# A change to a kernel

A Trainium2 kernel in raw Bass. Each change is traced through the code before it is run; then its result is given, and at the end why.

## The inputs

From the reference program:

~~~python
D_MODEL = 1024
BATCH = 1
SEQ = 256
DEPTH = 1
HEAD_DIM = 64
DIL_GROUPS = ((128, 1), (512, 4), (2048, 16))
A_HEADS_PER_GROUP = 4
A_HEADS = A_HEADS_PER_GROUP * len(DIL_GROUPS)
A_OUT = A_HEADS_PER_GROUP * HEAD_DIM
B_HEADS = 4
B_V_DIM = 2 * HEAD_DIM
B_OUT = B_HEADS * B_V_DIM
C_HEADS = 4
C_OUT = C_HEADS * HEAD_DIM
IDX_HEADS = 8
IDX_DIM = 64
TOPK_MAX = 256
D_FF = 2816
NUM_BUCKETS = 32
MAX_DISTANCE = 2048
BIAS_HEADS = A_HEADS + B_HEADS + C_HEADS
Q_BLOCK = 128
RMS_EPS = 1e-6
A_QKV_COLS = 3 * A_HEADS * HEAD_DIM
B_QK_COLS = 4 * B_HEADS * HEAD_DIM
B_V_COLS = B_HEADS * B_V_DIM
C_COLS = C_HEADS * HEAD_DIM + 2 * HEAD_DIM
IDX_COLS = IDX_HEADS * IDX_DIM + IDX_DIM + IDX_HEADS
GATE_COLS = 3 * D_MODEL
N_IN = A_QKV_COLS + B_QK_COLS + B_V_COLS + C_COLS + IDX_COLS + GATE_COLS
CTX_LEN = 256
GRID_W = 64
HY_WIDTH = 512
HY_BANDS = 16
HY_EMB = 2 * HY_BANDS + 1
HY_FILTER_ORDER = 64
HY_DECAY_TARGET = 1e-2
HY_DECAY_SHORT = 0.3
HY_DECAY_LONG = 1.5
def setup_inputs(seed=0):
    out = dict(first_inputs(seed))
    for name, value in second_inputs(seed + 1).items():
        if name != "x":
            out[name + "_2"] = value
    return out
def setup_inputs(seed=0):
    import zlib
    import numpy as np
    out = dict(_drawn_inputs(seed))
    spreads = {}
    factors = {'diff_lambda': 3.464,
     'hy_conv_b_2': 3.187,
     'hy_ffn_b1_2': 4.201,
     'hy_ffn_b2_2': 2.736,
     'hy_freq_2': 7.518,
     'rw_ln_b_2': 7.163}
    for name, (base, spread) in spreads.items():
        noise = np.random.default_rng([zlib.crc32(name.encode()), seed]).standard_normal(out[name].shape)
        drawn = base * np.exp(spread * noise) if base else spread * noise
        out[name] = jnp.asarray(drawn.astype(out[name].dtype))
    for name, factor in factors.items():
        out[name] = (out[name] * factor).astype(out[name].dtype)
    return out
~~~

## The kernel

This version passes the check below. Parts that the changes do not touch are left out, as marked.

~~~python
import math
from contextlib import ExitStack
import concourse.bass as bass
import numpy as np
from concourse import mybir
P = 128
T = 256
TT = T // P
D = 1024
KC = D // P
D_FF = 2816
FC = D_FF // P
# ... lines 13 to 15 left out
A_HEADS, B_HEADS, C_HEADS, IDX_HEADS = 12, 4, 4, 8
# ... lines 17 to 34 left out
AX_X = mybir.AxisListType.X
AX_XY = mybir.AxisListType.XY
# ... lines 37 to 42 stand in the diff
    def mark(self, name):
        self.first[name] = len(self.src)
# ... lines 45 to 56 left out
VEC_A = ["ffn1_norm", "mix_norm", "ffn2_norm", "norm1_pre_2", "norm2_pre_2", "c_2", "c_ctx_2", "mod_b_2",
         "diff_out_norm", "qk_gain"]
VEC_A_ROWS = [8, 8, 8, 8, 8, 8, 8, 48, 1, 6]
# ... lines 60 to 62 left out
ROW_A = {n: sum(VEC_A_ROWS[:i]) for i, n in enumerate(VEC_A)}
# ... lines 64 to 66 left out
class Sems:
    def __init__(self, nc, ctx, phase):
        self.nc, self.ctx, self.phase, self.made = nc, ctx, phase, {}
        ctx.callback(self.clear)
# ... lines 71 to 78 left out
class Chain:
    def __init__(self, eng, sem):
        self.eng, self.sem, self.n = eng, sem, 0
# ... lines 82 to 92 left out
def load_tiles(g, sp, upto):
    st = g.stream
    while g.issued < min(upto, len(st.src)):
        i = g.issued
        if i >= R:
            sp.wait_ge(g.tiles_split, i - R + 1)
        n, src = st.src[i]
# ... lines 100 to 102 left out
        sp.dma_start(dst, src).then_inc(g.tile_loaded[i % R], 16)
        g.issued += 1
def wait_tile(g, eng, i):
    eng.wait_ge(g.tile_loaded[i % R], 16 * (i // R + 1))
# ... lines 107 to 130 stand in the diff
    for k, i in enumerate(tiles):
        split(i)
        if k >= 2:
            after(k - 2)
    for k in range(max(0, len(tiles) - 2), len(tiles)):
        after(k)
# ... lines 137 to 140 left out
def rms_transposed(g, nc, S, src, dst, gain, shift):
# ... lines 142 to 147 left out
    def dve(eng, ch):
# ... lines 149 to 152 left out
        for t in range(TT):
            nc.vector.tensor_scalar(xn[:, t], src[:, t], ss[:, 4 + t:5 + t], None, ALU.mult).then_inc(S["normed"], 1)
        for q in range(4):
# ... lines 156 to 164 left out
            ins.then_inc(S["xt"], 1)
# ... lines 166 to 179 left out
class Normed:
    def __init__(self, nc, g, S, src, xn, j):
        self.nc, self.g, self.S, self.src, self.xn, self.j = nc, g, S, src, xn, j
# ... lines 183 to 195 left out
    def pool(self, pool):
        pool.wait_ge(self.S["n_inverse"], 1)
        for t in range(TT):
            self.nc.gpsimd.tensor_scalar(self.xn[:, t], self.src[:, t], self.g.ss[:, 6 + t:7 + t], None, ALU.mult
                                         ).then_inc(self.S["normed"], 1)
# ... lines 201 to 219 left out
    def act_hi(self, act, q):
        act.wait_ge(self.S["n_scaled"], q + 1)
        self.nc.scalar.copy(self.place(0, q), self.g.xquarter[:]).then_inc(self.S["n_hi"], 1)
    def dve_lo(self, dve, q):
        dve.wait_ge(self.S["n_hi"], q + 1)
        self.nc.vector.tensor_tensor(self.place(1, q), self.g.xquarter[:], self.place(0, q).bitcast(F32), ALU.subtract
# ... lines 226 to 233 stand in the diff
        return (self.g.ps[:, 4 + q, k * P:k * P + P], self.gain[:, kk:kk + 1],
                self.pair[0][:, kk, P * t:P * t + P], self.pair[1][:, kk, P * t:P * t + P])
# ... lines 236 to 241 left out
    def pe_half(self, pe, half):
# ... lines 243 to 270 stand in the diff
        nc.vector.reciprocal(g.ss[:, 6:8], g.ss[:, 4:6]).then_inc(S["rstd"], 1)
def setup_phase(nc, g, I):
    with ExitStack() as ctx:
        S = Sems(nc, ctx, "setup")
# ... lines 275 to 279 left out
        lamv = ctx.enter_context(nc.sbuf_tensor("lam_rows", [P, 4 * HD + 8], F32))
        n_rows = 16 * (len(VEC_A) + len(VEC_B) + 1 + 6 + 2)
        block = ctx.enter_context(nc.Block(no_gpsimd_drain=True))
# ... lines 283 to 310 left out
        def _(sp):
            sp.dma_start(g.ident[:], I["k_ident"]).then_inc(S["ident"], 16)
            put_rows(sp, VEC_B, VEC_B_ROWS, ROW_B, 1)
            sp.dma_start(g.x[:], I["x"].rearrange("b (t p) d -> p (b t) d", p=P)).then_inc(S["x"], 16)
            load_tiles(g, sp, 2)
            load_tiles(g, sp, R)
            sp.dma_start(g.causal[:], I["k_causal"]).then_inc(g.bias_stored, 16)
            sp.wait_ge(S["x"], 16)
            sp.wait_ge(S["dbias"], 1)
            sp.dma_start(g.bias_dram, dbias[:]).then_inc(g.bias_stored, 16)
        @block.tensor
        def _(pe):
            pe.wait_ge(S["ident"], 16)
            pe.wait_ge(S["rows"], n_rows)
            nc.tensor.transpose(g.ps[:, 0, 0:NA], rows[0:NA, 0, :], g.ident[0:NA, 0:NA])
            for h in range(2):
                nc.tensor.transpose(g.ps[:, 3, 12 * h:12 * h + 12], paired(wide[:])[:, 0, h], g.ident[0:12, 0:12])
            nc.tensor.transpose(g.ps[:, 1, 0:NB], rows[0:NB, 1, :], g.ident[0:NB, 0:NB]).then_inc(S["cols"], 1)
            pe.wait_ge(S["buckets"], 48)
            nc.tensor.matmul(g.ps[0:BIAS_HEADS, 2, 0:DIST], buckets[:, 0:BIAS_HEADS], buckets[:, BIAS_HEADS:],
                             start=True, stop=True).then_inc(S["bias_ps"], 1)
        @block.vector
        def _(dve):
# ... lines 334 to 343 left out
            pair = lamv[:, 0:256].rearrange("p (a b e) -> p a b e", a=2, b=2)
            ch(nc.vector.tensor_tensor(pair[:, :, 0, :], pair[:, :, 0, :], pair[:, :, 1, :], ALU.mult))
            nc.vector.tensor_reduce(lamv[:, 256:258], pair[:, :, 0, :], AX_X, ALU.add).then_inc(S["lamsum"], 1)
            dve.wait_ge(S["lamexp"], 1)
# ... lines 348 to 353 stand in the diff
        side = beside(S, ctx, name) if beside else None
        late = [ctx.enter_context(nc.sbuf_tensor(f"{name}_late_{part}", [P, LATE, T], F32R)) for part in ("hi", "lo")]
# ... lines 356 to 369 stand in the diff
        def hidden(m):
# ... lines 371 to 375 left out
        def _(sp):
            if side:
                side.start_loads(sp)
                for k in range(2 * pairs):
                    load_tiles(g, sp, first + k + R + 1)
                    side.load(sp, k)
                side.load_context(sp)
            load_tiles(g, sp, down0 + pairs + R)
            if side:
                side.store(sp)
# ... lines 386 to 448 left out
        def _(pool):
            if side:
                side.pool_start(pool)
            pool.wait_ge(S["rstd_copied"], 1)
            for m in range(pairs):
                if side and m == 5:
                    side.pool(pool)
                pool.wait_ge(S["silu"], m + 1)
                nc.gpsimd.tensor_tensor(both(silu[:, m % 2]), both(silu[:, m % 2]), per_token(rstd), ALU.mult).then_inc(S["weighed"], 1)
            if side:
                side.normed.pool(pool)
# ... lines 460 to 494 left out
class Gates:
    def __init__(self, nc, g, S, pr, parts, i0, n):
        self.nc, self.g, self.S, self.pr, self.parts, self.i0, self.n = nc, g, S, pr, parts, i0, n
# ... lines 498 to 505 left out
        ring, (hi, lo) = self.weights(q)
# ... lines 507 to 512 left out
        ring, (hi, lo) = self.weights(q)
# ... lines 514 to 516 left out
    def pe(self, pe, q):
        pe.wait_ge(*self.sem_of("gate_lo", self.g.tiles_split, q))
# ... lines 519 to 528 left out
    def copy_out(self, act, m):
# ... lines 530 to 543 left out
def mixer_phase(nc, g):
    with ExitStack() as ctx:
        S = Sems(nc, ctx, "mix")
        def sb(name, shape):
            return ctx.enter_context(nc.sbuf_tensor(name, shape, F32))
        pr = sb("proj", [P, TT, N_IN])
        ps = g.ps
        in0 = g.stream.first["w_in"]
        n_all = g.stream.first["w_branch_a"] - in0
# ... lines 553 to 560 stand in the diff
            def _(sp):
                load_tiles(g, sp, in0 + n_in + R)
            @block.tensor
            def _(pe):
                entry.pe(pe)
                for k in range(n_in):
                    if k >= 4:
                        pe.wait_ge(S1["copied"], k - 3)
                    column_product(nc, g, pe, in0 + k, ps[:, k % 4, :], entry if k == 0 else None)
            def copy_out(k):
# ... lines 571 to 574 left out
            def _(act):
                entry.act(act)
                act.wait_ge(S1["rstd"], 1)
                def copy(k):
                    wait_used(g, act, in0 + k)
                    dst, src = copy_out(k)
                    for t in range(TT):
                        ins = nc.scalar.activation(dst[:, t], src[:, t], ACT.Copy, scale=g.ss[:, 6 + t:7 + t])
                    ins.then_inc(S1["copied"], 1)
                with_splits(lambda i: split_hi(nc, g, act, i) if i >= in0 + 2 else None, tiles, copy)
            @block.vector
            def _(dve):
                entry.dve(dve)
                for i in tiles[2:]:
                    split_lo(nc, g, dve, i)
        mixer_attention(nc, g, pr, in0 + n_in, n_all - n_in)
        mixer_out(nc, g, pr)
def mixer_attention(nc, g, pr, gate0, n_gates):
    with ExitStack() as ctx:
        S = Sems(nc, ctx, "att")
# ... lines 595 to 599 left out
        parts = [ctx.enter_context(nc.sbuf_tensor(f"gate_{part}", [P, 2, WT // 4], F32R)) for part in ("whi", "wlo")]
# ... lines 601 to 610 left out
            def _(sp):
                skew = bass.AP(tensor=g.bias_dram.tensor, offset=0, ap=[[1, P], [DIST, BIAS_HEADS], [1, T]])
                sp.wait_ge(g.bias_stored, 32)
                sp.dma_start(g.bias[:], skew).then_inc(S1["skewed"], 16)
                sp.dma_start(flip[:], g.I["k_flip"]).then_inc(S1["skewed"], 16)
                load_tiles(g, sp, gate0 + 2 + R)
# ... lines 617 to 656 left out
            def _(pool):
                gates.lo(pool, 0)
                gates.lo(pool, 1)
                pool.wait_ge(S1["inverse"], 1)
                for n in (1, 3, 5):
                    nc.gpsimd.tensor_tensor(*scaled(n), ALU.mult).then_inc(S1["unit1"], 1)
                    if n == 1:
                        gates.lo(pool, 2)
                        gates.lo(pool, 3)
                for w in range(4, 10):
                    gates.lo(pool, w)
# ... lines 668 to 734 left out
def index_scores(nc, g, pr, qt, score, gates):
    with ExitStack() as ctx:
        S = Sems(nc, ctx, "idx")
# ... lines 738 to 742 left out
        block = ctx.enter_context(nc.Block(no_gpsimd_drain=True))
        pairs = [(t, m) for t in range(TT) for m in range(IDX_HEADS // 2)]
        @block.sync
        def _(sp):
            load_tiles(g, sp, gates.i0 + 3 + R)
        @block.gpsimd
        def _(pool):
            for w in range(10, 14):
                gates.lo(pool, w)
        @block.tensor
        def _(pe):
            for i, (t, m) in enumerate(pairs):
                nk = causal_keys(t)[0]
                if i >= 2:
                    pe.wait_ge(S["relu"], i - 1)
                for u in range(2):
                    lo = HD * u
                    mm = nc.tensor.matmul(ps[:, 2 * (i % 2) + u, 0:nk], qt[lo:lo + HD, QI + m, P * t:P * t + P],
                                          qt[lo:lo + HD, QI + 4, 0:nk], start=True, stop=True)
                mm.then_inc(S["raw"], 1)
                if i in (1, 2, 5, 7):
                    gates.pe(pe, {1: 8, 2: 9, 5: 10, 7: 11}[i])
        @block.scalar
        def _(act):
            gates.copy_out(act, 1)
            for i, (t, m) in enumerate(pairs):
                nk = causal_keys(t)[0]
                if i in (3, 4, 7):
                    gates.hi(act, {3: 10, 4: 11, 7: 12}[i])
                act.wait_ge(S["raw"], i + 1)
                if i >= 2:
                    act.wait_ge(S["added"], 2 * (i - 1))
                b = 2 * (i % 2)
                nc.scalar.activation(relu[:, i % 2, :, 0:nk], ps[:, b:b + 2, 0:nk], ACT.Relu, scale=HD ** -0.5).then_inc(S["relu"], 1)
            gates.hi(act, 13)
# ... lines 778 to 797 left out
    src = sc if r == 0 else wk
# ... lines 799 to 818 left out
        S = Sems(nc, ctx, "sm")
# ... lines 820 to 830 left out
        block = ctx.enter_context(nc.Block(no_gpsimd_drain=True))
# ... lines 832 to 853 left out
        def _(sp):
            load_tiles(g, sp, gates.i0 + gates.n + R)
        @block.gpsimd
        def _(pool):
            for w in range(14, 4 * gates.n):
                gates.lo(pool, w)
# ... lines 860 to 1034 left out
def column_product(nc, g, pe, i, bank, entry=None):
# ... lines 1036 to 1051 left out
def turn_rows(nc, g, pe, S, src, dst_name, n, bank0=0):
# ... lines 1053 to 1066 left out
def turned_hi(nc, g, act, S, pair, dst_name, n, bank0=0):
    for q in range(TT * n // 4):
        act.wait_ge(S[dst_name + "_turned"], q + 1)
        nc.scalar.copy(*turned_place(g, pair[0], q, n, bank0)).then_inc(S[dst_name + "_hi"], 1)
def turned_lo(nc, g, dve, S, pair, dst_name, n, bank0=0):
    for q in range(TT * n // 4):
        dve.wait_ge(S[dst_name + "_hi"], q + 1)
        lo, src = turned_place(g, pair[1], q, n, bank0)
        hi = turned_place(g, pair[0], q, n, bank0)[0]
        nc.vector.tensor_tensor(lo, src, hi.bitcast(F32), ALU.subtract).then_inc(S[dst_name], 1)
def mixer_out(nc, g, pr):
    with ExitStack() as ctx:
        S = Sems(nc, ctx, "mo")
# ... lines 1080 to 1086 stand in the diff
        br0 = g.stream.first["w_branch_a"]
        out0 = g.stream.first["w_out"]
        a, c, b0, b1 = range(br0, br0 + 4)
        block = ctx.enter_context(nc.Block(no_gpsimd_drain=True))
        def turned_o(part, q):
            x = g.xt2[part][:, :, P * (q % 2):P * (q % 2) + P]
# ... lines 1093 to 1103 left out
        def _(sp):
            load_tiles(g, sp, out0 + 4 + R)
        @block.scalar
        def _(act):
            def hi_o(q):
# ... lines 1109 to 1112 left out
                else:
                    nc.scalar.copy(dst, from_).then_inc(S["ot_hi"], 1)
# ... lines 1115 to 1118 left out
            def hi_y(q):
                act.wait_ge(S["yt_turned"], q + 1)
                nc.scalar.copy(*turned_y(0, q)).then_inc(S["yt_hi"], 1)
# ... lines 1122 to 1136 left out
            split_hi(nc, g, act, out0)
            hi_y(0)
            hi_y(1)
            split_hi(nc, g, act, out0 + 1)
            hi_y(2)
# ... lines 1142 to 1147 stand in the diff
                pool.wait_ge(S["gated"], 3 + t)
                nc.gpsimd.tensor_tensor(y[:, t], y[:, t], tmp[:, t], ALU.add).then_inc(S["y_ac"], 1)
        @block.vector
        def _(dve):
            ch = Chain(dve, S["dve"])
            v = nc.vector
            def lo_o(q):
# ... lines 1155 to 1157 left out
                if q >= 2:
                    v.scalar_tensor_tensor(dst, from_, dnorm, hi, ALU.mult, ALU.subtract).then_inc(S["ot"], 1)
                else:
                    v.tensor_tensor(dst, from_, hi, ALU.subtract).then_inc(S["ot"], 1)
# ... lines 1162 to 1168 left out
            def lo_y(q):
                dve.wait_ge(S["yt_hi"], q + 1)
                dst, from_ = turned_y(1, q)
                v.tensor_tensor(dst, from_, turned_y(0, q)[0].bitcast(F32), ALU.subtract).then_inc(S["yt"], 1)
# ... lines 1173 to 1205 left out
            split_lo(nc, g, dve, out0 + 2)
            split_lo(nc, g, dve, out0 + 3)
            for t in range(TT):
                if t:
                    wait_used(g, dve, out0 + 3)
                else:
# ... lines 1212 to 1217 stand in the diff
                for n, k in enumerate(chunks):
# ... lines 1219 to 1258 left out
            part(out0 + 3, 0, 6, 4, False, True).then_inc(S["first_summed"], 1)
            part(out0 + 2, 1, 4, 4, False, False).then_inc(g.split_used, 1)
            part(out0 + 3, 1, 6, 4, False, True).then_inc(g.split_used, 1)
def token_product(nc, g, pe, lhs, i0, n_tiles, k0=0):
# ... lines 1263 to 1278 left out
def allocate(nc, ctx, g):
# ... lines 1280 to 1283 left out
    g.ring = sb("ring", [P, R, WT])
    g.ident, g.va, g.vb = sb("ident", [P, P]), sb("va", [P, NA]), sb("vb", [P, NB])
    g.ones, g.pairs = sb("ones", [P, T]), sb("pairs", [P, 2, 12])
    g.lam, g.ss = sb("lam", [P, 1]), sb("ss", [P, 8])
    g.x, g.xquarter = sb("x", [P, TT, D]), sb("xquarter", [P, 4, P])
    with ExitStack() as same:
        g.ex_first = same.enter_context(nc.sbuf_tensor("ex_first", [P, 2, WT], F32))
    g.xt2 = [ctx.enter_context(nc.sbuf_tensor(f"xt_{part}", [P, KC, T], F32R)) for part in ("hi", "lo")]
    g.tile_loaded = [ctx.enter_context(nc.semaphore(f"tile_loaded_{i}")) for i in range(R)]
# ... lines 1293 to 1298 stand in the diff
        st.mark(name)
        for c in range(0, D_FF, 256):
            for w in (gate, up):
                st.add(WT, w[:, c:c + 256].rearrange("(k p) n -> p k n", p=P))
# ... lines 1303 to 1309 left out
def first_block(nc, g, I, ctx, dump=None):
# ... lines 1311 to 1369 left out
class Modulation:
    steps = {k: 2 if k in (5, 8, 11, 14, 17) else 1 for k in range(2, 21)}
    TAPS, NORM, LAST, SPEC = 6, 12, 13, 14
    def __init__(self, nc, g, I, S, ctx, name):
        def sb(nm, shape, scope=ctx):
            return scope.enter_context(nc.sbuf_tensor(f"{name}_{nm}", shape, F32))
        self.nc, self.g, self.I, self.S, self.ps = nc, g, I, S, g.ps
# ... lines 1377 to 1387 left out
        self.normed = Normed(nc, g, S, self.cx, g.xn, 1)
# ... lines 1389 to 1398 left out
        I, S = self.I, self.S
        self.load_tile(sp, 0)
        for dst, src in ((self.feat[:], I["k_feat"]), (self.w1[:], I["hy_ffn_w1_2"][0]), (self.w2[:], I["hy_ffn_w2_2"][0]),
                         (self.w3[:], I["hy_ffn_w3_2"][0])):
# ... lines 1403 to 1405 left out
        for dst, src in ((self.fz[:], I["k_fz"].rearrange("(t p) n -> p t n", p=P)),
                         (self.decay[:], I["k_decay"].rearrange("(t p) n -> p t n", p=P))):
# ... lines 1408 to 1412 left out
        src = self.I["mod_w_2"][0][:, 256 * i:256 * i + 256].rearrange("(k p) n -> p k n", p=P)
# ... lines 1414 to 1420 left out
        S = self.S
# ... lines 1422 to 1437 left out
        S = self.S
# ... lines 1439 to 1441 left out
    def pe(self, pe, k):
        S, ps, mm_, fz = self.S, self.ps, self.nc.tensor.matmul, self.fz
# ... lines 1444 to 1481 left out
        if self.SPEC <= k < self.SPEC + 4:
            j = k - self.SPEC
            pe.wait_ge(S["spectrum"], j + 1)
            for t in range(TT):
                side = self.fsum if j < 2 else self.fdiff
# ... lines 1487 to 1545 left out
        S, nc, g = self.S, self.nc, self.g
# ... lines 1547 to 1550 left out
        S, nc = self.S, self.nc
# ... lines 1552 to 1565 left out
    def side(self, j):
# ... lines 1567 to 1571 left out
        S, tt = self.S, self.nc.gpsimd.tensor_tensor
# ... lines 1573 to 1581 left out
        S, g, ps, v, arg, k2 = self.S, self.g, self.ps, self.nc.vector, self.arg, self.k2
# ... lines 1583 to 1616 left out
        S, g, v = self.S, self.g, self.nc.vector
# ... lines 1618 to 1637 left out
def feature_product(g, nc, pe, S, i0, n_chunks, x, banks=4, after={}):
# ... lines 1639 to 1658 left out
def mix_neighbours(v, ch, dst, src, own, prev, nxt, add=None):
# ... lines 1660 to 1669 left out
class UnitKeys:
    def __init__(self, nc, g, I, S, sb, keys, banks, squares=None):
        self.nc, self.g, self.I, self.S, self.keys, self.banks = nc, g, I, S, keys, banks
        self.squares, self.norm = squares or sb("key_squares", [P, PAIRS, T]), sb("key_norm", [RW_HEADS, 2, T])
        self.sum, self.back = sb("head_sum", [P, PAIRS * RW_HEADS]), sb("head_back", [RW_HEADS, RW_WIDTH])
# ... lines 1675 to 1713 left out
def context_phase(nc, g, I, z):
    with ExitStack() as ctx:
        S = Sems(nc, ctx, "ctx")
        def sb(name, shape):
            return ctx.enter_context(nc.sbuf_tensor(name, shape, F32))
# ... lines 1719 to 1725 stand in the diff
        @block.sync
        def _(sp):
            units.load(sp)
            load_tiles(g, sp, i0 + 5)
            load_lora(g, sp, I, 0)
            load_tiles(g, sp, i0 + 5 + R)
        @block.tensor
        def _(pe):
            feature_product(g, nc, pe, S, i0, 9, g.xt2, after={7: units.pe_sums, 8: units.pe_back})
        @block.gpsimd
        def _(pool):
            normed.pool(pool)
            pool.wait_ge(S["keys_mixed"], PAIRS)
            units.pool(pool)
        @block.scalar
        def _(act):
# ... lines 1742 to 1744 left out
            def copy_out(k):
                for n in range(2 * k, min(2 * k + 2, 9)):
                    wait_feature(g, act, S, i0, n, 8)
                    nc.scalar.copy(raw[:, n, :], g.ps[:, n % 4, 0:T]).then_inc(S["fcopied"], 1)
                if k == 0:
                    normed.act_squares(act)
                if k == 1:
                    normed.act_root(act)
                if k == 2:
                    act.wait_ge(S["keys_mixed"], PAIRS)
# ... lines 1755 to 1761 stand in the diff
            act.wait_ge(S["consts"], 96)
        @block.vector
        def _(dve):
            ch = Chain(dve, S["dve"])
            def mix(k):
# ... lines 1767 to 1775 left out
                if k == 0:
                    normed.dve_mean(dve)
                if k == 1:
                    normed.dve_inverse(dve)
                if k == 3:
                    units.dve_sums(dve)
# ... lines 1782 to 1788 stand in the diff
        S = Sems(nc, ctx, "proj2")
        def sb(name, shape):
            return ctx.enter_context(nc.sbuf_tensor("pj_" + name, shape, F32))
        raw = sb("raw", [P, 4, T])
# ... lines 1793 to 1799 stand in the diff
        tiles = range(i0, i0 + nf // 2)
        features = IN2_ORDER
        block = ctx.enter_context(nc.Block(no_gpsimd_drain=True))
        @block.sync
        def _(sp):
            for dst, src in ((fz[:], I["k_fz"].rearrange("(t p) n -> p t n", p=P)), (gi[:], I["k_gi"].rearrange("(k p) n -> p k n", p=P)),
                             (alt[:], I["k_alt"])):
                sp.dma_start(dst, src).then_inc(S["consts"], 16)
            units.load(sp)
            load_lora(g, sp, I, 0)
            load_tiles(g, sp, i0 + nf // 2 + R)
        @block.tensor
        def _(pe):
# ... lines 1813 to 1844 left out
            feature_product(g, nc, pe, S, i0, nf, g.xt2, banks,
                            after={11: turn, 13: spectrum, 18: key_sums, 21: lambda pe: back(pe, 0), 24: last})
        @block.gpsimd
        def _(pool):
            pool.wait_ge(S["mixed"], 8)
            nc.gpsimd.tensor_tensor(zh[:, 4:8], zh[:, 4:8], zh[:, 8:12], ALU.mult).then_inc(S["z"], 1)
            pool.wait_ge(S["mixed"], 16)
            units.pool(pool)
        @block.scalar
        def _(act):
            def copy_out(k):
                for n in (2 * k, 2 * k + 1):
                    wait_feature(g, act, S, i0, n, nf - 1)
                    if n >= 4:
                        act.wait_ge(S["mixed"], n - 3)
                    nc.scalar.copy(raw[:, n % 4, :], ps[:, n % banks, 0:T]).then_inc(S["fcopied"], 1)
                if k == 5:
                    act.wait_ge(S["zturn"], 1)
                    for t in range(TT):
                        nc.scalar.copy(zt[:, t], ps[:, 4 + t, :]).then_inc(S["zt"], 1)
# ... lines 1865 to 1868 left out
                if k == 10:
# ... lines 1870 to 1876 stand in the diff
            v = nc.vector
            def mix(n):
# ... lines 1879 to 1905 left out
            def after(k):
# ... lines 1907 to 1920 left out
                    units.dve_inverse(dve)
# ... lines 1922 to 1928 stand in the diff
            return ctx.enter_context(nc.sbuf_tensor(f"{name}_{n}", shape, F32))
# ... lines 1930 to 1933 left out
        if not ctx_only:
# ... lines 1935 to 1942 left out
        S = Sems(nc, ctx, name + "i")
# ... lines 1944 to 1951 left out
        before = States(nc, g, S, store, part, st, ctx_only, 0) if d else None
# ... lines 1953 to 1955 left out
        block = ctx.enter_context(nc.Block(no_gpsimd_drain=True))
# ... lines 1957 to 1960 left out
        first, last = (CH - 1, 0) if d else (0, CH - 1)
# ... lines 1962 to 1964 left out
            def _(sp):
                sp.wait_ge(S["lora"], 1)
                load_lora(g, sp, I, 1)
# ... lines 1968 to 2079 left out
def recurrence_chunks(nc, g, ar, bk, tok, pc, store, part, ctx_only, name, d):
    with ExitStack() as ctx:
        def sb(nm, shape):
            return ctx.enter_context(nc.sbuf_tensor(f"{name}c_{nm}", shape, F32))
        S = Sems(nc, ctx, name + "c")
# ... lines 2085 to 2101 left out
        block = ctx.enter_context(nc.Block(no_gpsimd_drain=True))
# ... lines 2103 to 2247 left out
        def _(pool):
            tt, copy = nc.gpsimd.tensor_tensor, nc.gpsimd.tensor_copy
# ... lines 2250 to 2350 left out
class States:
    def __init__(self, nc, g, S, store, part, st, ctx_only, d):
        self.nc, self.g, self.S, self.store, self.part, self.st, self.ctx_only, self.d = nc, g, S, store, part, st, ctx_only, d
        self.moves = NCH if ctx_only else NCH - 1
# ... lines 2355 to 2357 left out
        nc, S, st, ps, part = self.nc, self.S, self.st, self.g.ps, self.part
# ... lines 2359 to 2405 left out
def recurrence_states(nc, g, store, part, st, ctx_only, name, d):
    with ExitStack() as ctx:
# ... lines 2408 to 2413 stand in the diff
            for n in range(NCH):
# ... lines 2415 to 2425 stand in the diff
            for n in range(states.moves):
                states.dve_step(dve, n)
                if normed and 1 <= n < 5:
                    normed.dve_lo(dve, n - 1)
                if normed and n < 4:
                    normed.dve_scale(dve, n)
            if not ctx_only:
                states.dve_outputs(dve)
def merge_phase(nc, g, I, z, yh, store):
    with ExitStack() as ctx:
        S = Sems(nc, ctx, "mg")
# ... lines 2437 to 2440 left out
        hsel = sb("hsel", [P, 2])
# ... lines 2442 to 2448 stand in the diff
        ps, v = g.ps, nc.vector
        i0, hy0, rw0, out0 = (g.stream.first[n] for n in ("w_gates", "hy_proj", "rw_proj", "w_out_2"))
        block = ctx.enter_context(nc.Block(no_gpsimd_drain=True))
# ... lines 2452 to 2456 left out
        def _(sp):
            for dst, src in ((lng[:], I["rw_ln_g_2"].to_broadcast([P, RW_WIDTH])), (lnb[:], I["rw_ln_b_2"].to_broadcast([P, RW_WIDTH])),
                             (gup[:], I["rw_g_up_2"][0]), (hsel[:], I["k_headsel"]), (post[:], g.post_dram[0:1, 0].to_broadcast([P, D]))):
                sp.dma_start(dst, src).then_inc(S["consts"], 16)
            load_tiles(g, sp, out0 + 4)
            freed = {s: max(i for i in range(out0, out0 + R) if i % R in (s, s + 1)) for s in (0, 2)}
            for s in sorted(freed, key=freed.get):
                sp.wait_ge(g.tiles_split, freed[s] + 1)
                load_expert_pair(nc, g, sp, I, 0, s + 2, s + 2)
# ... lines 2466 to 2476 left out
        def _(pe):
# ... lines 2478 to 2520 left out
            tile_product(nc, g, pe, g.xt2, out0, 1, 0, True, False).then_inc(g.split_used, 1)
            tile_product(nc, g, pe, g.xt2, out0 + 1, 1, 2, False, False).then_inc(g.split_used, 1)
            pe.wait_ge(S["mt"], 4)
            tile_product(nc, g, pe, g.xt2, out0 + 2, 0, 4, False, False)
            tile_product(nc, g, pe, g.xt2, out0 + 3, 0, 6, False, True).then_inc(S["first_tile"], 1)
            tile_product(nc, g, pe, g.xt2, out0 + 2, 1, 4, False, False).then_inc(g.split_used, 1)
            tile_product(nc, g, pe, g.xt2, out0 + 3, 1, 6, False, True).then_inc(g.split_used, 1)
        @block.scalar
        def _(act):
            def gate(i):
                wait_used(g, act, i0 + i)
# ... lines 2532 to 2538 stand in the diff
                    act.wait_ge(S["var"], 1)
# ... lines 2540 to 2542 left out
            nc.scalar.copy(g.xt2[0][:, 0:4], yh[:]).then_inc(S["yh_hi"], 1)
# ... lines 2544 to 2546 left out
            for t in range(TT):
                nc.scalar.copy(*branch_rows(0, t)).then_inc(S["yt_hi"], 1)
            split_hi(nc, g, act, out0 + 1)
            def hi(q):
                act.wait_ge(S["mt_turned"], q + 1)
                nc.scalar.copy(*turned_mixed(0, q)).then_inc(S["mt_hi"], 1)
# ... lines 2553 to 2556 left out
            for t in range(TT):
                wait_sum(act, t, out0 + 3, 2)
# ... lines 2559 to 2563 left out
                act.wait_ge(S["next_mean"], t + 1)
                nc.scalar.activation(g.ss[:, 4 + t:5 + t], g.ss[:, 2 + t:3 + t], ACT.Sqrt).then_inc(S["next_root"], 1)
# ... lines 2566 to 2572 stand in the diff
            v.memset(ss[:, 6:8], 0.0).then_inc(S["q"], 1)
            ch(v.tensor_reduce(st[:, :, 0], heads(y), AX_X, ALU.add))
            ch(v.tensor_scalar(st[:, :, 0], st[:, :, 0], 1.0 / HD, None, ALU.mult))
            for t in range(TT):
                m3 = st[:, t, 0].unsqueeze(2).to_broadcast([P, RW_HEADS, HD])
                ch(v.tensor_tensor(cen[:, t].rearrange("p (h e) -> p h e", e=HD), y[:, t].rearrange("p (h e) -> p h e", e=HD), m3, ALU.subtract))
# ... lines 2579 to 2594 left out
            v.tensor_tensor(g.xt2[1][:, 0:4], yh[:], g.xt2[0][:, 0:4].bitcast(F32), ALU.subtract).then_inc(S["yh"], 1)
# ... lines 2596 to 2612 left out
            def mix(t):
# ... lines 2614 to 2642 left out
def expert_slot(g, n, first=False):
# ... lines 2644 to 2651 left out
        src = I[("exp_w1_2", "exp_w3_2")[j // KC]][0].rearrange("e (k p h) f -> p (e k) (h f)", h=2, p=P)
    else:
        src = I["exp_w2_2"][0].rearrange("e (k p h) n -> p (e k) (h n)", h=4, p=P)
# ... lines 2655 to 2660 left out
def router_phase(nc, g, I, xet, mt, aff):
    with ExitStack() as ctx:
        S = Sems(nc, ctx, "rt")
# ... lines 2664 to 2668 left out
        with ExitStack() as early:
            xt = early.enter_context(nc.sbuf_tensor("rt_xt", [P, KC, T], F32))
# ... lines 2671 to 2673 left out
        gain, shift = g.scale[:, 2, :], g.shift[:, 2, :]
        block = ctx.enter_context(nc.Block(no_gpsimd_drain=True))
        @block.sync
        def _(sp):
            sp.dma_start(rw[:].rearrange("p (j h) e -> p j (h e)", h=2), I["router_w_2"][0].rearrange("(j p h) e -> p j (h e)", p=P, h=2)
                         ).then_inc(S["consts"], 16)
            sp.dma_start(iota[:], I["k_iota"]).then_inc(S["consts"], 16)
            load_expert_pair(nc, g, sp, I, 0, 0, None)
            for j in range(R + 2, ER + 2, 2):
                load_expert_pair(nc, g, sp, I, 0, j, j)
# ... lines 2684 to 2717 left out
        def _(act):
            act.wait_ge(S["turned"], 1)
            for k in range(4, 8):
                ins = nc.scalar.activation(xt[:, k], ps[:, k // 2, T * (k % 2):T * (k % 2) + T], ACT.Identity,
                                           scale=gain[:, k:k + 1], bias=shift[:, k:k + 1])
                if k > 5:
                    ins.then_inc(S["xt_late"], 1)
            act.wait_ge(S["max"], 1)
            for t in range(TT):
                nc.scalar.activation(aff[:, t], ps[:, 4, NE * t:NE * t + NE], ACT.Exp, bias=st[:, t, 1:2],
                                     accum_out=st[:, t, 2:3]).then_inc(S["exp"], 1)
            for t in range(TT):
                nc.scalar.copy(xn_hi[:, t], g.xn[:, t]).then_inc(S["xn_hi"], 1)
        @block.gpsimd
        def _(pool):
            pool.wait_ge(S["logits"], 1)
            for t in range(TT):
                pool.wait_ge(S["xn_hi"], t + 1)
                nc.gpsimd.tensor_tensor(xn_lo[:, t], g.xn[:, t], xn_hi[:, t].bitcast(F32), ALU.subtract).then_inc(S["xn_lo"], 1)
# ... lines 2737 to 2740 left out
                v.tensor_scalar(g.xn[:, t], g.x[:, t], g.ss[:, 6 + t:7 + t], None, ALU.mult).then_inc(S["normed"], 1)
# ... lines 2742 to 2770 left out
        S = Sems(nc, ctx, "ex")
# ... lines 2772 to 2780 left out
        block = ctx.enter_context(nc.Block(no_gpsimd_drain=True))
# ... lines 2782 to 2901 left out
def second_block(nc, g, I, out_dram, dump=None):
    with ExitStack() as ctx:
# ... lines 2904 to 2908 left out
        with ExitStack() as rec:
# ... lines 2910 to 2915 left out
            with ExitStack() as c1:
                g.xn = c1.enter_context(nc.sbuf_tensor("xn", [P, TT, D], F32))
# ... lines 2918 to 2928 left out
            with ExitStack() as c1:
                g.xn = c1.enter_context(nc.sbuf_tensor("xn_lat", [P, TT, D], F32))
# ... lines 2931 to 2942 left out
        with ExitStack() as c1:
            g.xn = c1.enter_context(nc.sbuf_tensor("xn_moe", [P, TT, D], F32))
# ... lines 2945 to 2994 left out
    g.I = I
    g.stream = Stream()
# ... lines 2997 to 3009 left out
    arrays, I = {}, {}
# ... lines 3011 to 3013 left out
        I[name] = nc.dram_tensor(f"in_{name}", a.shape, mybir.dt.from_np(a.dtype), kind="ExternalInput").ap()
    for name, a in (constants() | constants_2()).items():
        arrays[name] = a
        I[name] = nc.dram_tensor(name, a.shape, mybir.dt.from_np(a.dtype), kind="ExternalInput").ap()
# ... lines 3018 to 3021 left out
~~~

## The check

Each version is built for the chip and then run in the instruction-level simulator with its race detector on. The run must end, and the outputs must be finite and agree with the reference within bounds. A version can fail by a data race, a semaphore race, a deadlock, NaN or inf, wrong values, a read of memory that it has not written, or a refusal by the build. The simulator fills memory that was never written with NaN and refuses most reads of bytes that still belong to an earlier tile. The race detector takes semaphore waits and drains, with what follows from them, as order. Queue order serves between TensorE's matmuls and transposes, except in the row-tile case below; on another engine it does not order a compute instruction's write after an earlier compute instruction's read, whatever the distance. It also counts as data races, when nothing orders them, two engines on one PSUM bank and 32-partition quadrant, reads included; two matmuls from different row tiles of one tiling mode into one bank and quadrant; and two Pool instructions in which different Q7 cores both read or both write the same 16 partitions, the cores being counted from each operand's start partition. A wait on an engine's compute instruction covers its earlier compute instructions. Most reads of SBUF or PSUM bytes last written under another tensor's name are refused, padding included.

## Change 1, to the kernel above

~~~diff
--- before.py
+++ after.py
@@ -37,6 +37,7 @@
 WT = 2048
 R = 4
 H = 3
+SPLIT_FROM = 101600 // 4
 class Stream:
     def __init__(self):
         self.src, self.first = [], {}
@@ -107,24 +108,33 @@
 def tile3(g, i, k):
     n = g.stream.src[i][0]
     return g.ring[:, i % R, 0:n].rearrange("p (k n) -> p k n", k=k)
-def split_buffers(nc, ctx, g, name):
-    g.whi = ctx.enter_context(nc.sbuf_tensor(f"{name}_whi", [P, H, WT], F32R))
-    g.wlo = ctx.enter_context(nc.sbuf_tensor(f"{name}_wlo", [P, H, WT], F32R))
+def split_buffers(nc, ctx, g):
+    with ExitStack() as same:
+        same.enter_context(nc.sbuf_tensor("below_splits", [P, SPLIT_FROM], F32))
+        g.whi = same.enter_context(nc.sbuf_tensor("whi", [P, H, WT], F32R))
+        g.wlo = same.enter_context(nc.sbuf_tensor("wlo", [P, H, WT], F32R))
+def split_slot(i):
+    return (i + 2) % H
 def split_hi(nc, g, act, i):
     s, n = i, g.stream.src[i][0]
     wait_tile(g, act, i)
     if s >= H:
         act.wait_ge(g.split_used, s - H + 1)
-    nc.scalar.copy(g.whi[:, s % H, 0:n], g.ring[:, i % R, 0:n]).then_inc(g.hi_done, 1)
+    nc.scalar.copy(g.whi[:, split_slot(i), 0:n], g.ring[:, i % R, 0:n]).then_inc(g.hi_done, 1)
 def split_lo(nc, g, dve, i):
     s, n = i, g.stream.src[i][0]
     dve.wait_ge(g.hi_done, s + 1)
-    nc.vector.tensor_tensor(g.wlo[:, s % H, 0:n], g.ring[:, i % R, 0:n], g.whi[:, s % H, 0:n].bitcast(F32),
+    nc.vector.tensor_tensor(g.wlo[:, split_slot(i), 0:n], g.ring[:, i % R, 0:n], g.whi[:, split_slot(i), 0:n].bitcast(F32),
+                            ALU.subtract).then_inc(g.tiles_split, 1)
+def pool_split_lo(nc, g, pool, i):
+    s, n = i, g.stream.src[i][0]
+    pool.wait_ge(g.hi_done, s + 1)
+    nc.gpsimd.tensor_tensor(g.wlo[:, split_slot(i), 0:n], g.ring[:, i % R, 0:n], g.whi[:, split_slot(i), 0:n].bitcast(F32),
                             ALU.subtract).then_inc(g.tiles_split, 1)
 def split_pair(g, pe, i, k):
     s, n = i, g.stream.src[i][0]
     pe.wait_ge(g.tiles_split, s + 1)
-    return [w[:, s % H, 0:n].rearrange("p (k n) -> p k n", k=k) for w in (g.whi, g.wlo)]
+    return [w[:, split_slot(i), 0:n].rearrange("p (k n) -> p k n", k=k) for w in (g.whi, g.wlo)]
 def wait_used(g, eng, i):
     eng.wait_ge(g.split_used, i + 1)
 def with_splits(split, tiles, after):
@@ -226,8 +236,9 @@
                                      ).then_inc(self.S["n_xt"], 1)
 class Entry:
     order = [(0, 0), (1, 0), (0, 1), (1, 1)]
-    def __init__(self, nc, g, S, src, gain, pair, first):
+    def __init__(self, nc, g, S, src, gain, pair, first, ready=0):
         self.nc, self.g, self.S, self.src, self.gain, self.pair, self.first = nc, g, S, src, gain, pair, first
+        self.ready = ready
     def quarter(self, q, k):
         t, half = self.order[q]
         kk = 4 * half + k
@@ -243,28 +254,32 @@
         pe.wait_ge(self.S["xt"], 2 * half + 2)
     def act(self, act):
         nc, g, S = self.nc, self.g, self.S
-        split_hi(nc, g, act, self.first)
+        if self.ready < 1:
+            split_hi(nc, g, act, self.first)
         for q in range(4):
             act.wait_ge(S["turned"], q + 1)
             for k in range(4):
                 ps, gain, hi, lo = self.quarter(q, k)
                 ins = nc.scalar.activation(hi, ps, ACT.Copy, scale=gain)
             ins.then_inc(S["xt_hi"], 1)
-        split_hi(nc, g, act, self.first + 1)
+        if self.ready < 2:
+            split_hi(nc, g, act, self.first + 1)
         for t in range(TT):
             nc.scalar.activation(g.xn[:, t], self.src[:, t], ACT.Square, accum_out=g.ss[:, t:t + 1]).then_inc(S["squares"], 1)
         act.wait_ge(S["mean"], 1)
         nc.scalar.activation(g.ss[:, 4:6], g.ss[:, 2:4], ACT.Sqrt).then_inc(S["root"], 1)
     def dve(self, dve):
         nc, g, S = self.nc, self.g, self.S
-        split_lo(nc, g, dve, self.first)
+        if self.ready < 1:
+            split_lo(nc, g, dve, self.first)
         for q in range(4):
             dve.wait_ge(S["xt_hi"], q + 1)
             for k in range(4):
                 ps, gain, hi, lo = self.quarter(q, k)
                 ins = nc.vector.scalar_tensor_tensor(lo, ps, gain, hi.bitcast(F32), ALU.mult, ALU.subtract)
             ins.then_inc(S["xt"], 1)
-        split_lo(nc, g, dve, self.first + 1)
+        if self.ready < 2:
+            split_lo(nc, g, dve, self.first + 1)
         dve.wait_ge(S["squares"], TT)
         nc.vector.tensor_scalar(g.ss[:, 2:4], g.ss[:, 0:2], 1.0 / D, EPS, ALU.mult, ALU.add).then_inc(S["mean"], 1)
         dve.wait_ge(S["root"], 1)
@@ -348,6 +363,7 @@
             ch(nc.vector.tensor_tensor(lamv[:, 260:261], lamv[:, 258:259], lamv[:, 259:260], ALU.subtract))
             ch(nc.vector.tensor_scalar(g.lam[:], lamv[:, 260:261], LAM_INIT, None, ALU.add))
 LATE = 8
+NEXT = 2
 def ffn_phase(nc, g, name, gain_row, beside=None):
     with ExitStack() as ctx:
         S = Sems(nc, ctx, name)
@@ -356,14 +372,13 @@
         early = [ctx.enter_context(nc.sbuf_tensor(f"{name}_hid_{part}", [P, FC - LATE, T], F32R)) for part in ("hi", "lo")]
         silu = ctx.enter_context(nc.sbuf_tensor(f"{name}_silu", [P, 2, 2 * T], F32))
         tmp = ctx.enter_context(nc.sbuf_tensor(f"{name}_tmp", [P, 2 * T], F32))
-        split_buffers(nc, ctx, g, name)
         xt, ps = g.xt2, g.ps
         first = g.stream.first[name]
         down0 = g.stream.first[name + "_down"]
-        entry = Entry(nc, g, S, g.x, g.va[:, gain_row:gain_row + KC], xt, first)
+        entry = Entry(nc, g, S, g.x, g.va[:, gain_row:gain_row + KC], xt, first, 1 if side else 0)
         diag, rstd = g.xquarter[:, 0:2], g.xquarter[:, 2:4].rearrange("p a n -> p (a n)")
         pairs = FC // 2
-        tiles = list(range(first, down0 + pairs))
+        tiles = list(range(first, down0 + pairs + NEXT))
         block = ctx.enter_context(nc.Block(no_gpsimd_drain=True))
         def both(x):
             return x.rearrange("p (f t) -> p f t", f=2)
@@ -553,8 +568,7 @@
         n_in = -(-GATE_COL // 256)
         with ExitStack() as inner:
             S1 = Sems(nc, inner, "mixin")
-            split_buffers(nc, inner, g, "mixin")
-            entry = Entry(nc, g, S1, g.x, g.va[:, ROW_A["mix_norm"]:ROW_A["mix_norm"] + KC], g.xt2, in0)
+            entry = Entry(nc, g, S1, g.x, g.va[:, ROW_A["mix_norm"]:ROW_A["mix_norm"] + KC], g.xt2, in0, NEXT)
             tiles = list(range(in0, in0 + n_in))
             block = inner.enter_context(nc.Block(no_gpsimd_drain=True))
             @block.sync
@@ -1080,7 +1094,6 @@
         def sb(name, shape):
             return ctx.enter_context(nc.sbuf_tensor(name, shape, F32))
         ps, o = g.ps, g.o
-        split_buffers(nc, ctx, g, "mixout")
         y, tmp, sq = pr[:, :, 0:D], pr[:, :, D:2 * D], pr[:, :, 2 * D:2 * D + 512]
         st = sb("st", [P, TT, 8])
         dnorm = col(g, "diff_out_norm")
@@ -1142,6 +1155,7 @@
             hi_y(3)
             split_hi(nc, g, act, out0 + 2)
             split_hi(nc, g, act, out0 + 3)
+            split_hi(nc, g, act, out0 + 4)
         @block.gpsimd
         def _(pool):
             for t in range(TT):
@@ -1212,6 +1226,8 @@
                     dve.wait_ge(S["first_summed"], 4)
                 xs = g.x[:, t]
                 v.tensor_tensor(xs, summed(4, t), xs, ALU.add)
+                if t == 0:
+                    split_lo(nc, g, dve, out0 + 4)
         @block.tensor
         def _(pe):
             def turn(src, t, chunks, bank, turned):
@@ -1293,6 +1309,7 @@
     g.hi_done, g.tiles_split, g.split_used = (
         ctx.enter_context(nc.semaphore(n)) for n in ("hi_done", "tiles_split", "split_used"))
     g.issued = 0
+    split_buffers(nc, ctx, g)
 def first_stream(st, I):
     def ffn(name):
         gate, up = I[f"{name}_w_gate"][0], I[f"{name}_w_up"][0]
@@ -1719,7 +1736,6 @@
         raw, table = sb("ctx_raw", [P, 9, T]), sb("ctx_table", [P, 1])
         normed = Normed(nc, g, S, g.x, g.xn, 0)
         units = UnitKeys(nc, g, I, S, sb, z[:, 4:8], (5, 6))
-        split_buffers(nc, ctx, g, "ctx")
         i0 = g.stream.first["w_state"]
         tiles = range(i0, i0 + 5)
         block = ctx.enter_context(nc.Block(no_gpsimd_drain=True))
@@ -1755,7 +1771,7 @@
                     units.act_squares(act)
                 if k == 3:
                     units.act_root(act)
-            with_splits(lambda i: split_hi(nc, g, act, i), tiles, copy_out)
+            with_splits(lambda i: split_hi(nc, g, act, i) if i >= i0 + NEXT else None, tiles, copy_out)
             nc.scalar.activation(table[:], g.ones[:, 0:1], ACT.Tanh)
             act.wait_ge(S["lora_mixed"], 1)
             nc.scalar.activation(z[0:64, 12, :], z[0:64, 12, :], ACT.Tanh)
@@ -1782,7 +1798,7 @@
                     units.dve_inverse(dve)
                 if k == 4:
                     units.dve_units(dve)
-            with_splits(lambda i: split_lo(nc, g, dve, i), tiles, mix)
+            with_splits(lambda i: split_lo(nc, g, dve, i) if i >= i0 + NEXT else None, tiles, mix)
             dve.wait_ge(S["normed"], TT)
 def project_phase(nc, g, I, z, zh, yh):
     with ExitStack() as ctx:
@@ -1793,7 +1809,6 @@
         fz, gi, alt = sb("fz", [P, TT, 2 * T + 1]), sb("gi", [P, 4, T]), sb("alt", [1, T])
         zt, ys, ny, cross = sb("zt", [P, TT, HY_W]), sb("ys", [P, 4, HY_W]), sb("ny", [1, HY_W]), sb("cross", [P, 4, T])
         units = UnitKeys(nc, g, I, S, sb, z[:, 4:8], (3, 6), zt[:].rearrange("p t n -> p (t n)").rearrange("p (c n) -> p c n", c=PAIRS))
-        split_buffers(nc, ctx, g, "proj")
         ps, hs = g.ps, g.hs
         i0 = g.stream.first["w_in_2"]
         nf, banks = HYC + RWC, 3
@@ -1870,7 +1885,7 @@
                     units.act_root(act)
                     act.wait_ge(S["mixed"], features.index(HYC + 12) + 1)
                     nc.scalar.activation(z[0:64, 12, :], z[0:64, 12, :], ACT.Tanh)
-            with_splits(lambda i: split_hi(nc, g, act, i), tiles, copy_out)
+            with_splits(lambda i: split_hi(nc, g, act, i) if i > i0 else None, tiles, copy_out)
         @block.vector
         def _(dve):
             ch = Chain(dve, S["dve"])
@@ -1922,7 +1937,8 @@
                 if k == 11:
                     dve.wait_ge(S["ny"], 1)
                     gate(0)
-            with_splits(lambda i: split_lo(nc, g, dve, i), tiles, after)
+            dve.wait_ge(g.tiles_split, i0 + 1)
+            with_splits(lambda i: split_lo(nc, g, dve, i) if i > i0 else None, tiles, after)
 def recurrence_phase(nc, g, I, z, store, ctx_only, name):
     with ExitStack() as ctx:
         def sb(n, shape):
@@ -2408,6 +2424,7 @@
         S = Sems(nc, ctx, name + "s")
         states = States(nc, g, S, store, part, st, ctx_only, d)
         normed = Normed(nc, g, S, g.x, g.xn, 0) if ctx_only else None
+        following = g.stream.first["w_in_2" if ctx_only else "w_gates"]
         block = ctx.enter_context(nc.Block(no_gpsimd_drain=True))
         @block.tensor
         def _(pe):
@@ -2415,11 +2432,15 @@
                 states.pe_step(pe, n)
                 if normed and n < 4:
                     normed.pe(pe, n)
-        if normed:
-            @block.scalar
-            def _(act):
+        @block.scalar
+        def _(act):
+            split_hi(nc, g, act, following)
+            if normed:
                 for q in range(4):
                     normed.act_hi(act, q)
+        @block.gpsimd
+        def _(pool):
+            pool_split_lo(nc, g, pool, following)
         @block.vector
         def _(dve):
             states.dve_start()
@@ -2442,7 +2463,6 @@
         slg, q = sb("slg", [P, T]), sb("q", [P, PAIRS, T])
         cen, st = sb("cen", [P, TT, RW_WIDTH]), sb("st", [P, TT, 4, RW_HEADS])
         sq = z[:, 4:8, :].rearrange("p c n -> p (c n)").rearrange("p (t f) -> p t f", t=TT)
-        split_buffers(nc, ctx, g, "merge")
         mixed, tmp = sb("mixed", [P, TT, D]), sb("tmp", [P, TT, D])
         ss = sb("ss", [P, 8])
         y, vt = store["y"], store["v"]
@@ -2532,7 +2552,8 @@
                 nc.scalar.activation(gates[:, :, 256 * i:256 * i + 256],
                                      ps[:, i % 2, :].rearrange("p (t n) -> p t n", t=TT), ACT.Sigmoid).then_inc(S["gates"], 1)
             for k in range(10):
-                split_hi(nc, g, act, i0 + k)
+                if k:
+                    split_hi(nc, g, act, i0 + k)
                 if k == 1:
                     nc.scalar.activation(slg[:], z[:, 13, :], ACT.Sigmoid).then_inc(S["slg"], 1)
                 if k == 4:
@@ -2566,7 +2587,8 @@
         @block.vector
         def _(dve):
             ch = Chain(dve, S["dve"])
-            for i in range(3):
+            dve.wait_ge(g.tiles_split, i0 + 1)
+            for i in range(1, 3):
                 split_lo(nc, g, dve, i0 + i)
             for c in range(PAIRS):
                 ch(v.scalar_tensor_tensor(q[:, c], z[:, c], col(g, "rw_r_k_2", c), store["kmod"][:, c], ALU.mult, ALU.mult))
~~~

### Trace

1. Hunks in order.
- `SPLIT_FROM = 101600 // 4`: an offset of 25400 fp32, 101600 bytes.
- `split_buffers`: whi and wlo at one fixed place, in a stack that closes at once. `split_slot(i) = (i + 2) % 3` replaces `s % H`. `pool_split_lo` is new.
- `Entry`: `ready` skips zero, one or two splits on Act and DVE.
- `ffn_phase`: no local buffers, ready 1 with a side, `tiles` longer by NEXT = 2.
- `mixer_phase`: ready 2, no local buffers.
- `mixer_out`: one more `split_hi` and `split_lo`, tile `out0 + 4`.
- `allocate`: calls `split_buffers` last.
- `context_phase`: splits only from `i0 + NEXT`. `project_phase`: only `i > i0`, after a DVE wait.
- `recurrence_states`: Act splits hi and Pool splits lo of `following`.
- `merge_phase`: no split of `i0`, and a DVE wait first.

2. Placement. Each buffer is 3 * 2048 * 4 = 24576 bytes, together 49152. The printed persistent tensors are ring 32768, ident 512, va 114 * 4 = 456, ones 1024, pairs 96, lam 4, ss 32, x 8192, xquarter 2048 and xt2 16384, or 61516 bytes. Adding 101600 + 49152 gives 212268; vb adds at most 512, since its rows are transposed from partitions, giving 212780. The usable space is about 208 KiB, per the Trainium skill's SBUF page. Lines 1280 to 1283 and alignment are unseen, so the total cannot be closed, but the constant plainly puts the pair at the very top.

3. Can a phase's tensors reach the pair? In ffn, mixin, mixer_out, ctx, proj and merge the old code allocated 49152 bytes on top of the same tensors. If the pair now ends within a few hundred bytes of the limit, the other tensors of those phases end below it, up to that remainder. The mixer's `proj` is 2 * 7880 * 4 = 63040 bytes. The ffn's own tensors are 16384 + 28672 + 4096 + 2048 = 51200 without the side. These fit below 101600. Attention tensors may cover the pair, but no presplit tile lives through attention.

4. Which bytes must survive? Tile counts are 22 + 11 = 33 for ffn1, then w_in. GATE_COL is not printed; 4808 columns before the gates give 19 tiles, and 12 gate tiles follow. With 4 branch and 4 out tiles, ffn2 starts at 72 and w_state at 105. Slots: 33 and 34 in 2 and 0; 72 in 2; 105 and 106 in 2 and 0; 110 (w_in_2) in 1. The w_gates tile depends on nf. Only one tile is carried out of each recurrence, which leaves the other slots open to recurrence tensors. Which recurrence tensors stand there is in left-out lines; no printed line shows an overlap.

5. Slot reuse. Writing, reading and `split_pair` all use `split_slot(i)`; i and i + 3 share a slot exactly as under `s % H`. `split_hi` still waits `split_used >= s - 2`, which is the use of tile s - 3. No path keeps the old modulus in the printed lines.

6. ffn tail. `tiles` now has 35 entries. The loader goes to `down0 + pairs + R`, so tiles 33 and 34 are requested; load 33 waits `tiles_split >= 30`, load 34 waits 31. Split 33 waits `split_used >= 31` and split 34 waits 32. These are uses of tiles 30 and 31, both already split. The last hidden tile is k = 21, and `after(21)` runs at k = 23, far from the added entries. Does `after` tolerate k = 33 and 34? Its body is left out, so no fault can be rested on it.

7. Handover to the mixer. Entry with ready 2 skips 33 and 34 on both engines. Act then splits `i >= in0 + 2`, and DVE `tiles[2:]`. hi_done and tiles_split stand at 35, so split 35 gives 36 on both. No double count, no gap.

8. `mixer_out`. Act adds tile 72 after 71: `split_used >= 70`, the use of 69 = out0 + 1. PE increments for out0 + 1 before it needs anything from tile 72. `load_tiles(g, sp, out0 + 4 + R)` covers 72, whose load waits `tiles_split >= 69`. DVE does `split_lo(out0 + 4)` after the t = 0 sum, waiting hi_done 73. Could it overwrite wlo too early? Its hi_done wait follows Act's wait on split_used, so PE's reads of tile 69 are ordered before it. DVE then waits `out0 + 3` for t = 1; PE reaches that without DVE. No cycle. The ffn2 entry with ready 1 skips 72 and splits 73.

9. Context phase. Tiles 105 and 106 arrive split; the filter begins at 107 on both engines. `with_splits` still calls `after` for every k, so `copy_out` and `mix` keep their five trips.

10. `recurrence_states`. Is it entered once per recurrence? `before = States(..., 0) if d else None` runs direction 0's states elsewhere, and `normed` is created in `recurrence_states` with no test on d, which would compute the norm twice if entered twice. One entry is the consistent reading; the call is left out. Context loading goes below 105 + 5 + 4 = 114, so tile 110 is loaded. Act: hi_done becomes 111. Pool waits 111, subtracts, and tiles_split goes from 110 to 111. Operands are fp32 and F32R in SBUF with no PSUM, a form the router's Pool already uses for its lo part.

11. Pool is not drained at block end. Can its increment mix with DVE's? In `project_phase` DVE waits `tiles_split >= i0 + 1` before any new increment; merge does the same. PE's `split_pair` waits 111 before reading. SP's next load, tile 114 into ring slot 2 (the slot of 110), waits `tiles_split >= 111`, which is Pool's finished read. Act may begin 111 early, but it writes another slot. The next writer of slot 1 is tile 113, which waits for PE's use of 110, itself after Pool's increment. The chain closes.

12. Act in the states phase: `split_hi` precedes the four `act_hi`. It waits `split_used >= 108`, already reached in the context phase, so it cannot hold back Normed. The latent run gains the same pair of instructions on otherwise empty queues; project loads to `i0 + nf // 2 + R`, covering the w_gates tile. Merge skips k = 0 on Act and runs DVE from 1, with `wait_used` indices unchanged.

13. Names. Every presplit read is under whi or wlo, written under those names before. The early exit of the stack follows the existing `ex_first` form.

14. Weighing. No printed line gives a race, a cycle or a miscount. The riskiest new access is Pool's lo split in an undrained block, closed by `dve.wait_ge(g.tiles_split, i0 + 1)` and by PE's wait in `split_pair`. What remains open is overlap of recurrence tensors with the carried slot, and the exact fit at the top. The forecast is a pass.

Verdict before the run: it passes the check (chance of passing: 75 in 100).

### Result

The version passed the check.

## Why change 1 passed

A near version failed with a semaphore race:

~~~text
SemaphoreRace: DVE (I-12064) increments semaphore 106:tiles_split from 111 to 112 and is not ordered after PE (I-11208)'s wait for it >= 111, which can be met by Pool (I-11094) (incremented it to 111) and also by this update: on hardware the wait may pass after either.
~~~

From that version to this one:

~~~diff
--- before.py
+++ after.py
@@ -1938,4 +1938,5 @@
                     dve.wait_ge(S["ny"], 1)
                     gate(0)
+            dve.wait_ge(g.tiles_split, i0 + 1)
             with_splits(lambda i: split_lo(nc, g, dve, i) if i > i0 else None, tiles, after)
 def recurrence_phase(nc, g, I, z, store, ctx_only, name):
@@ -2587,4 +2588,5 @@
         def _(dve):
             ch = Chain(dve, S["dve"])
+            dve.wait_ge(g.tiles_split, i0 + 1)
             for i in range(1, 3):
                 split_lo(nc, g, dve, i0 + i)
~~~

The weakest point is the counter `tiles_split`, which Pool now raises for tile 110 and for the `w_gates` tile, between increments by DVE. For tile 110 (w_in_2), `pool_split_lo` in the states phase waits for `hi_done` 111, writes `g.wlo` and increments 110 to 111. DVE then does tile 111 in the projection. Its own wait, `hi_done` 112, comes from Act's copies. It does not include Pool's subtraction.

The line that holds is `dve.wait_ge(g.tiles_split, i0 + 1)`. DVE reaches 111 to 112 only after Pool's increment, so only Pool can meet PE's wait for 111 in `split_pair`.

The near version lacks that line in both phases. Its message names DVE's increment "from 111 to 112", PE's wait for 111 and Pool's increment to 111. Those numbers fit the projection. Had DVE counted first, PE could have passed at 111 with tile 110's low half unwritten. The message shows no run of that order. The same line in `merge_phase` guards the w_gates tile. The missing merge wait alone was not run.

The rule comes from the message: an increment must not be able to meet a wait meant for another engine's increment. The added line ensures this by ordering DVE's increment after Pool's; it does not order it after PE's wait.

On a chip. No chip run of this version is shown, and a pass in the simulator leaves that open.

The trace in hindsight. The forecast was right. Step 11 decided it: it asked whether Pool's increment could mix with DVE's and closed that with the DVE wait in both phases. The recount gives w_in_2 at tile 110 in slot 1, Pool's step from 110 to 111, and 212268 bytes before vb.

Step 2 lacked lines of `allocate`; step 3 leaned on that fit; step 4 lacked the recurrence tensors; step 6 lacked the body of `after`; step 10 inferred the single entry. The pass settles, for the simulator, that the build fits and that no overlap or repeated norm upset the check.

To carry over. When one split of a counted series moves to another engine, check that the next increment is ordered after the moved one, as by a wait for its count, or after the waits that count the moved one; a wait on the data's source semaphore alone does not give that order.
